# A change to a kernel

A Trainium2 kernel in raw Bass. Each change is traced through the code before it is run; then its result is given, and at the end why.

## The inputs

From the reference program:

~~~python
D_MODEL = 1024
BATCH = 1
SEQ = 512
DEPTH = 2
HEAD_DIM = 64
D_FF = 2816
D_PLE = 256
ATTN_Q_HEADS = 8
ATTN_KV_HEADS = 2
ATTN_GROUP = ATTN_Q_HEADS // ATTN_KV_HEADS
WINDOW = 128
ROPE_THETA = 500000.0
ROPE_DIM = HEAD_DIM // 4
MLSTM_HEADS = 4
MLSTM_CHUNK = 64
MLSTM_CONV = 4
GATE_CAP = 15.0
RWKV_HEADS = 4
RWKV_W_RANK = 64
RWKV_A_RANK = 64
RWKV_G_RANK = 128
RWKV_GN_EPS = 64e-5
NORM_EPS = 1e-6
NEG_INF = -1e30
ATTN_W = ATTN_Q_HEADS * HEAD_DIM
KV_W = ATTN_KV_HEADS * HEAD_DIM
MLSTM_W = MLSTM_HEADS * HEAD_DIM
RWKV_W = RWKV_HEADS * HEAD_DIM
D_MIX = ATTN_W + MLSTM_W + RWKV_W
ATTN_COLS = ATTN_W + 2 * KV_W
MLSTM_COLS = 4 * MLSTM_W + 2 * MLSTM_HEADS
RWKV_COLS = 3 * RWKV_W + RWKV_W_RANK + RWKV_A_RANK + RWKV_G_RANK
D_IN = ATTN_COLS + MLSTM_COLS + RWKV_COLS
DEPTH_2 = 1
N_HEADS_A = 8
N_KV_A = 2
GQA_GROUP = N_HEADS_A // N_KV_A
N_HEADS_B = 8
WIDTH_A = N_HEADS_A * HEAD_DIM
WIDTH_B = N_HEADS_B * HEAD_DIM
KV_WIDTH_A = N_KV_A * HEAD_DIM
CONV_WIDTH = 3
def setup_inputs(seed=0):
    out = dict(first_inputs(seed))
    for name, value in second_inputs(seed + 1).items():
        if name != "x":
            out[name + "_2"] = value
    return out
def setup_inputs(seed=0):
    import zlib
    import numpy as np
    out = dict(_drawn_inputs(seed))
    spreads = {}
    factors = {'attn_sinks': 6.024,
     'mlstm_i_bias': 8.0,
     'rwkv_k_k': 7.556,
     'rwkv_ln_b': 5.182,
     'ln_ffn2_post': 2.792,
     'ln_ple_pre': 3.942,
     'qa_norm_g_2': 8.0,
     'ka_norm_g_2': 8.0,
     'qb_norm_g_2': 6.523,
     'kb_norm_g_2': 8.0,
     'outa_norm_g_2': 4.639,
     'outb_norm_g_2': 4.156,
     'norm2_g_2': 3.239,
     'conv_b_2': 8.0}
    for name, (base, spread) in spreads.items():
        noise = np.random.default_rng([zlib.crc32(name.encode()), seed]).standard_normal(out[name].shape)
        drawn = base * np.exp(spread * noise) if base else spread * noise
        out[name] = __import__('jax').numpy.asarray(drawn.astype(out[name].dtype))
    for name, factor in factors.items():
        out[name] = (out[name] * factor).astype(out[name].dtype)
    return out
~~~

## The kernel

This version passes the check below. Parts that the changes do not touch are left out, as marked.

~~~python
from contextlib import ExitStack
import numpy as np
import concourse.bass as bass
from concourse import mybir
F32 = mybir.dt.float32
I32 = mybir.dt.int32
F32R = mybir.dt.float32r
ACT = mybir.ActivationFunctionType
ALU = mybir.AluOpType
AX = mybir.AxisListType.X
P = 128
S = 512
# ... lines 13 to 17 left out
DH = 64
NT = S // P
# ... lines 20 to 46 left out
MATS = ("ident", "ones", "halves", "swap", "strict_low", "strict_up", "incl_up", "causal")
# ... lines 48 to 54 left out
    def sb(self, name, shape, dt=F32):
        return self.ctx.enter_context(self.nc.sbuf_tensor(f"{self.name}_{name}", shape, dt))
# ... lines 57 to 59 left out
    def sem(self, name):
        s = self.sem_ctx.enter_context(self.nc.semaphore(f"{self.name}_{name}"))
        self.sems.append(s)
        return s
# ... lines 64 to 83 left out
        self.eng, self.sem, self.n = eng, sem, 0
# ... lines 85 to 111 left out
        self.n, self.slot, self.after, self.src = n, slot, after, src
# ... lines 113 to 158 left out
def products_down(nc, c, bank, n, x_hi, x_lo, first, final, halves=(0, 1)):
    W = c.W
    for i, (x, part) in enumerate(((x_hi, W.hi(n)), (x_hi, W.lo(n)), (x_lo, W.hi(n)))):
        for half in halves:
# ... lines 163 to 168 left out
    def __init__(self, c, t, post, half=False, bank=lambda n: 2 * n):
        self.c, self.t, self.post, self.half, self.bank = c, t, post, half, bank
# ... lines 171 to 238 left out
    def __init__(self, c, turn, srcs, slots, order, segments, before=None):
        self.c, self.turn, self.order, self.segments, self.before = c, turn, order, segments, before
        self.u0, self.tiles = len(c.W.units), len(srcs)
# ... lines 242 to 280 left out
    def tensor_row(self, pe, nc, k, operand, tiles, free=None):
# ... lines 282 to 411 left out
class Ffn(Up):
# ... lines 413 to 445 left out
    def scalar(self, act, nc):
        c, W = self.c, self.c.W
        W.hi_to(act, nc, self.u0 + EARLY)
        for n in range(UP):
# ... lines 450 to 457 left out
            else:
                act.wait_ge(c.product, self.f0 + q + 1)
                self.a.wait_free(act, q)
                nc.scalar.copy(self.a.hi(q), c.p[:, q % 2, :]).then_inc(c.act_hi, 1)
    def vector(self, dve, nc):
        c, W = self.c, self.c.W
        W.lo_to(dve, nc, self.u0 + EARLY)
        for n in range(UP):
# ... lines 466 to 468 left out
            if n % 2:
# ... lines 470 to 474 left out
                nc.vector.tensor_tensor(self.a.lo(q), c.p[:, q % 2, :], self.a.hi(q).bitcast(F32),
                                        ALU.subtract).then_inc(c.act_ready, 1)
    def end(self):
        return self.down.d0 + KF
class Proj(Up):
    def __init__(self, c, turn, w_in, tiles, gates, slots, order=IN_ORDER, segments=PAIRS, before=None):
# ... lines 481 to 492 left out
    def scalar(self, act, nc):
        c, W = self.c, self.c.W
        W.hi_to(act, nc, self.u0 + EARLY)
        for n in range(self.plain):
# ... lines 497 to 499 left out
            nc.scalar.copy(c.proj[:, n, :], c.ps[:, self.bank(n), :]).then_inc(c.stored, 1)
    def vector(self, dve, nc):
        self.c.W.lo_to(dve, nc, self.end())
class MixProj(Proj):
# ... lines 504 to 540 left out
        c, bank = self.c, self.c.ps[:, self.bank(n), :]
# ... lines 542 to 580 left out
    def vector_gates(self, dve, nc, n):
# ... lines 582 to 595 left out
        if n == GATE_T + 4:
# ... lines 597 to 599 left out
            nc.vector.tensor_tensor(low, low, run_max, ALU.subtract).then_inc(self.gate_rows, 1)
    def tokens_before(self, dve, nc, n):
        c, bank = self.c, self.c.ps[:, self.bank(n), :]
# ... lines 603 to 635 left out
class MixOut:
# ... lines 637 to 657 left out
    def scalar(self, act, nc):
        c = self.c
        for k in range(KD):
            nc.scalar.copy(self.hi(k), c.y[:, k, :]).then_inc(c.y_split, 1)
# ... lines 662 to 664 left out
    def vector(self, dve, nc):
        c = self.c
        for k in range(KD):
            dve.wait_ge(c.y_split, self.o0 + k + 1)
            nc.vector.tensor_tensor(self.lo(k), c.y[:, k, :], self.hi(k).bitcast(F32), ALU.subtract).then_inc(c.y_ready, 1)
# ... lines 670 to 774 left out
HEADS, GROUP, WIN = 8, 4, 128
ROPE_PARTNER = [(i + 8) % 16 + 16 * (i // 16) for i in range(32)]
AXIAL_PARTNER = [(i + 16) % 32 for i in range(32)]
class WindowAttention:
    SCALE = DH ** -0.5
    FIRST_BANK, SCORE_BANK, VALUE_BANK, TURN_BANK = 2, 4, 6, 7
    def __init__(self, st, c, proj, l, window_masks):
        self.st, self.c, self.proj, self.window_masks = st, c, proj, window_masks
        self.vec = c.vecs[:, l, :]
        self.masks = c.y[:, 4:6, :].rearrange("p a n -> p (a n)")[:, 0:3 * 2 * WIN].rearrange("p (a n) -> p a n", a=3)
        self.ident_r, self.ones_r = st.sb("ident_r", [P, P], F32R), st.sb("ones_r", [P, P], F32R)
        self.masks_r = st.sb("masks_r", [P, 3, 2 * WIN], F32R)
        self.turned_sin, self.rotated = st.sb("turned_sin", [P, S]), st.sb("rotated", [P, S])
        self.k_hi, self.k_lo = st.sb("k_hi", [P, 2, S], F32R), st.sb("k_lo", [P, 2, S], F32R)
# ... lines 789 to 791 left out
        self.top, self.neg_top = st.sb("top", [P, 2, NT]), st.sb("neg_top", [P, 2, NT], F32R)
        self.diag = st.sb("diag", [P, NT, P], F32R)
        self.sink_exp, self.share = st.sb("sink_exp", [P, 2, NT, 1]), st.sb("share", [P, 2, NT, 1])
        self.probs = st.sb("probs", [P, NT, 2 * WIN])
        self.o_tok = st.sb("o_tok", [P, NT, 2, DH])
        self.loaded, self.consts, self.ones_set = st.sem("loaded"), st.sem("consts"), st.sem("ones_set")
# ... lines 798 to 801 left out
        self.q_ready, self.rough, self.rough_read = st.sem("q_ready"), st.sem("rough"), st.sem("rough_read")
        self.tops, self.diag_ready, self.scored = st.sem("tops"), st.sem("diag_ready"), st.sem("scored")
        self.exps, self.sink_exps, self.pv_done = st.sem("exps"), st.sem("sink_exps"), st.sem("pv_done")
        self.summed, self.inverted, self.normed = st.sem("summed"), st.sem("inverted"), st.sem("normed")
# ... lines 806 to 814 left out
    def gpsimd(self, pool, nc):
# ... lines 816 to 818 left out
        nc.gpsimd.memset(self.v_tok[:, :, :, DH:DH + 1], 1.0).then_inc(self.ones_set, 1)
    def rough_scores(self, pe, nc, h):
# ... lines 821 to 824 left out
        if h == 0:
            pe.wait_ge(self.consts, 3)
        else:
            pe.wait_ge(self.rough_read, h)
# ... lines 829 to 837 left out
        m.then_inc(self.rough, 1)
    def scores(self, pe, nc, h):
# ... lines 840 to 842 left out
        for b in range(2):
# ... lines 844 to 846 left out
            for j in (2 * b, 2 * b + 1):
# ... lines 848 to 852 left out
                if j == 0:
                    pe.wait_ge(self.diag_ready, h + 1)
                m = nc.tensor.matmul(o, self.ones_r[:, :], self.diag[:, j:last, :], start=False, stop=(j % 2 == 1))
            m.then_inc(self.scored, 1)
    def values(self, pe, nc, h):
        c, g = self.c, h // GROUP
        pe.wait_ge(self.exps, 2 * (h + 1))
        if h:
            pe.wait_ge(self.normed, h)
        for n in range(NT):
            o = c.ps[:, self.VALUE_BANK, n * (DH + 1):(n + 1) * (DH + 1)]
            if n:
                nc.tensor.matmul(o, self.probs[:, n - 1, WIN:2 * WIN], self.v_tok[:, n - 1, g, :], start=True, stop=False)
            m = nc.tensor.matmul(o, self.probs[:, n, 0:WIN], self.v_tok[:, n, g, :], start=(n == 0), stop=True)
        m.then_inc(self.pv_done, 1)
    def turn_back(self, pe, nc, t):
        c = self.c
        pe.wait_ge(self.normed, 2 * t + 2)
# ... lines 871 to 873 left out
            m = nc.tensor.transpose(c.ps[:, self.TURN_BANK, n * P:(n + 1) * P], self.o_tok[:, n, :, :], c.mat["ident"])
        m.then_inc(self.transposed, 1)
    def tensor_after(self, pe, nc, n):
# ... lines 877 to 884 left out
        if n >= 6 and n % 2 == 0:
# ... lines 886 to 888 left out
            if h == 1:
                pe.wait_ge(self.v_copied, 1)
                pe.wait_ge(self.ones_set, 1)
# ... lines 892 to 900 left out
    def first_of_q(self, act, nc, h):
        act.wait_ge(self.roped, h // 2 + 2)
        if h >= 3:
            act.wait_ge(self.scored, 2 * (h - 2))
        half = self.half_of(h)
        nc.scalar.copy(self.q_both[half, h % 3, :], self.c.proj[half, AQ_T + h // 2, :]).then_inc(self.q_firsts, 1)
    def first_of_k(self, act, nc, g):
        for half in range(2):
            nc.scalar.copy(self.k_hi[self.half_of(half), g, :], self.c.proj[self.half_of(g), AK_T, :]).then_inc(self.k_firsts, 1)
    def exponents(self, act, nc, h):
        c = self.c
        act.wait_ge(self.tops, h + 1)
# ... lines 913 to 916 left out
        for b in range(2):
            act.wait_ge(self.scored, 2 * h + b + 1)
            if h:
                act.wait_ge(self.pv_done, h)
# ... lines 921 to 923 left out
    def copy_out(self, act, nc, t):
        act.wait_ge(self.transposed, t + 1)
        nc.scalar.copy(self.c.y[:, t, :], self.c.ps[:, self.TURN_BANK, :]).then_inc(self.out_copied, 1)
    def scalar_after(self, act, nc, n):
        c = self.c
        if n == 3:
            act.wait_ge(c.consts_loaded, 48)
            nc.scalar.copy(self.ident_r[:, :], c.mat["ident"]).then_inc(self.consts, 1)
            nc.scalar.copy(self.ones_r[:, :], c.mat["ones"]).then_inc(self.consts, 1)
        if n == 4:
            act.wait_ge(self.loaded, 16)
            nc.scalar.copy(self.masks_r[:, :, :], self.masks).then_inc(self.consts, 1)
# ... lines 936 to 968 left out
    def rest_of_k(self, dve, nc, g):
        half_of = self.half_of
        dve.wait_ge(self.k_firsts, 2 * (g + 1))
        for half in range(2):
            nc.vector.tensor_tensor(self.k_lo[half_of(half), g, :], self.c.proj[half_of(g), AK_T, :],
                                    self.k_hi[half_of(g), g, :].bitcast(F32), ALU.subtract).then_inc(self.k_ready, 1)
    def rest_of_q(self, dve, nc, h):
        half_of = self.half_of
        dve.wait_ge(self.q_firsts, h + 1)
        nc.vector.tensor_tensor(self.q_both[half_of(h + 1), h % 3, :], self.c.proj[half_of(h), AQ_T + h // 2, :],
                                self.q_both[half_of(h), h % 3, :].bitcast(F32), ALU.subtract).then_inc(self.q_ready, 1)
    def maxima(self, dve, nc, h):
        c = self.c
        dve.wait_ge(self.rough, h + 1)
        first = c.ps[:, self.FIRST_BANK:self.FIRST_BANK + 2, :].rearrange("p b (n k) -> p (b n) k", n=2)
        nc.vector.tensor_reduce(self.top[:, h % 2, :], first, AX, ALU.max).then_inc(self.rough_read, 1)
        dve.wait_ge(self.rough_read, h + 1)
# ... lines 986 to 989 left out
        nc.vector.tensor_scalar(self.neg_top[:, h % 2, :], self.top[:, h % 2, :], self.sinks[:, h:h + 1], -1.0, ALU.max,
                                ALU.mult).then_inc(self.tops, 1)
        dve.wait_ge(self.tops, h + 1)
        if h:
            dve.wait_ge(self.scored, 2 * h)
        nc.vector.tensor_tensor(self.diag[:, :, :], c.mat["ident"].unsqueeze(1).to_broadcast([P, NT, P]),
                                self.neg_top[:, h % 2, :].bitcast(F32).unsqueeze(2).to_broadcast([P, NT, P]),
                                ALU.mult).then_inc(self.diag_ready, 1)
    def normalise(self, dve, nc, h):
        c, t = self.c, h // 2
        dve.wait_ge(self.pv_done, h + 1)
        dve.wait_ge(self.sink_exps, h + 1)
        o = c.ps[:, self.VALUE_BANK, 0:NT * (DH + 1)].rearrange("p (n d) -> p n d", n=NT)
        nc.vector.tensor_tensor(self.share[:, h % 2, :, :], o[:, :, DH:DH + 1], self.sink_exp[:, h % 2, :, :],
                                ALU.add).then_inc(self.summed, 1)
        dve.wait_ge(self.summed, h + 1)
        nc.vector.reciprocal(self.share[:, h % 2, :, :], self.share[:, h % 2, :, :]).then_inc(self.inverted, 1)
        dve.wait_ge(self.inverted, h + 1)
        if t:
            dve.wait_ge(self.transposed, t)
        nc.vector.tensor_tensor(self.o_tok[:, :, h % 2, :], o[:, :, 0:DH],
                                self.share[:, h % 2, :, :].to_broadcast([P, NT, DH]), ALU.mult).then_inc(self.normed, 1)
# ... lines 1012 to 1038 left out
class RwkvFactors:
    BOUND_BANKS, SCORE_BANKS, VALUE_BANK = (2, 3), (4, 5), 6
    def __init__(self, st, c, proj, attention, l, loras, reset):
        self.st, self.c, self.proj, self.attention = st, c, proj, attention
# ... lines 1043 to 1082 left out
    def tensor_after(self, pe, nc, n):
        c, mix, attention = self.c, self.mix, self.attention
        if n == 11:
            pe.wait_ge(self.kk_squared, 2)
            pe.wait_ge(attention.normed, 2)
# ... lines 1088 to 1093 left out
        if n == 13:
            pe.wait_ge(self.up_loaded, 32)
            self.proj.wait_tile(pe, R_T + WA_AT)
            pe.wait_ge(attention.rough_read, 4)
# ... lines 1098 to 1108 left out
        if n == 15:
            pe.wait_ge(self.lora_in, 1)
            pe.wait_ge(attention.rough_read, 5)
# ... lines 1112 to 1114 left out
        if n == 17:
            pe.wait_ge(attention.rough_read, 6)
# ... lines 1117 to 1128 left out
    def scalar_after(self, act, nc, n):
# ... lines 1130 to 1137 left out
        if n == 12:
            act.wait_ge(self.kk_inverted, 1)
            for j in range(2):
                nc.scalar.copy(self.kk_wide[:, j, :, :, :],
                               self.kk_len[:, j, :, :].unsqueeze(3).to_broadcast([P, NT, 2, DH])).then_inc(self.kk_widened, 1)
# ... lines 1143 to 1170 left out
    def vector_after(self, dve, nc, n):
# ... lines 1172 to 1193 left out
        if n == 16:
            dve.wait_ge(self.up_loaded, 32)
            for j in range(2):
# ... lines 1197 to 1200 left out
                nc.vector.tensor_tensor(self.cum_prev[:, j, :], self.cum[:, j, :], self.cum_prev[:, j, :],
                                        ALU.subtract).then_inc(self.cum_ready, 1)
# ... lines 1203 to 1221 left out
def recurrence_stage(nc, c, l, selectors, loras, chunk_masks):
    with Stage(nc, c, f"rec{l}") as st:
# ... lines 1224 to 1244 left out
        var_root, normed, turned_back = st.sem("var_root"), st.sem("normed"), st.sem("turned_back")
# ... lines 1246 to 1266 left out
        half = lambda i: slice(DH * (i % 2), DH * (i % 2) + DH)
# ... lines 1268 to 1277 left out
        with nc.Block() as block:
            @block.sync
            def _(sp):
# ... lines 1281 to 1284 left out
            def _(pool):
# ... lines 1286 to 1290 left out
            def _(pe):
# ... lines 1292 to 1427 left out
                def turn_back(t):
                    pe.wait_ge(normed, t + 1)
# ... lines 1430 to 1482 left out
                        m = nc.tensor.transpose(c.ps[:, (MAX_BANK, SUM_BANK)[j], n * P:(n + 1) * P], hid[:, n, 2 * j:2 * j + 2, :], c.mat["ident"])
# ... lines 1484 to 1547 left out
            def _(act):
                def rows_of(t):
# ... lines 1550 to 1552 left out
                    nc.scalar.copy(tok[:, t % 3, QA:QB + 1:2, :], c.ps[:, ROW_BANKS[0], :]).then_inc(tok_ready, 1)
                    nc.scalar.copy(tok[:, t % 3, QK:QV + 1, :], c.ps[:, ROW_BANKS[1], :]).then_inc(tok_ready, 1)
                def powers(t, i):
                    act.wait_ge(squared, STEPS * t + i)
                    if i == STEPS:
                        nc.scalar.copy(power[:, i % 2, 0], by_head(quarter(SQ_BANK, 0))).then_inc(power_ready, 1)
                    else:
                        nc.scalar.copy(power[:, i % 2].rearrange("p o h n -> p (o h n)"), c.ps[:, SQ_BANK, :]).then_inc(power_ready, 1)
                def solution(t):
# ... lines 1562 to 1564 left out
                    nc.scalar.copy(X[:, t % 2].rearrange("p h o d -> p (h o d)"), c.ps[:, T_BANK, :]).then_inc(x_copied, 1)
                def steps_of_state(t):
                    for k in range(2):
# ... lines 1568 to 1570 left out
                        nc.scalar.copy(GH[:, t % 2, k].rearrange("p j n -> p (j n)"), quarter(ROW_BANKS[k], 0)).then_inc(gh_copied, 1)
# ... lines 1572 to 1603 left out
                nc.scalar.copy(run_hi, run_max).then_inc(run_first, 1)
                act.wait_ge(loaded, 48)
                nc.scalar.copy(select_r[:, :, :], select[:, :, :]).then_inc(run_first, 1)
# ... lines 1607 to 1610 left out
                for j in range(2):
                    act.wait_ge(gate_done, j + 1)
                    nc.scalar.copy(gate[:, j, :], c.ps[:, j, :]).then_inc(gate_ready, 1)
                act.wait_ge(u_turned, 1)
                nc.scalar.copy(u_col[:, :, :], c.ps[:, MAX_BANK, 0:NT * M_HEADS]).then_inc(u_copied, 1)
# ... lines 1616 to 1652 left out
            def _(dve):
# ... lines 1654 to 1722 left out
                def centre(t):
# ... lines 1724 to 1728 left out
                    nc.vector.scalar_tensor_tensor(out=y[:, :, :], in0=y_mean[:, :].unsqueeze(2).to_broadcast([P, R_HEADS, DH]),
# ... lines 1730 to 1733 left out
                def norm(t):
                    dve.wait_ge(var_root, t + 1)
                    ch.link(nc.vector.reciprocal(y_inv[:, :], y_var[:, :]))
                    nc.vector.tensor_tensor(y[:, :, :], y[:, :, :], y_inv[:, :].unsqueeze(2).to_broadcast([P, R_HEADS, DH]),
                                            ALU.mult).then_inc(normed, 1)
                def finish(t):
                    cols = slice(t * P, (t + 1) * P)
# ... lines 1741 to 1747 left out
                def exponent(h, s):
# ... lines 1749 to 1753 left out
                    nc.vector.tensor_scalar(weight[:, i % 2, 0:S - s * P], c.ps[:, MAX_BANK, s * P:S], col, col,
                                            ALU.max, ALU.subtract).then_inc(below_ready, 1)
                def weigh(h, s):
                    i = NT * h + s
                    dve.wait_ge(w_ready, i + 1)
                    ch.link(nc.vector.tensor_tensor(weight[:, i % 2, 0:P], weight[:, i % 2, 0:P], c.mat["causal"], ALU.mult))
# ... lines 1760 to 1765 left out
                def normalise(h):
                    dve.wait_ge(nd_done, h + 1)
                    dve.wait_ge(floored, 1)
                    o = c.ps[:, SUM_BANK, 0:NT * (DH + 1)].rearrange("p (n d) -> p n d", n=NT)
                    d = den[:, :, h:h + 1]
                    ch.link(nc.vector.tensor_scalar(d, o[:, :, DH:DH + 1], -1.0, None, ALU.mult))
                    ch.link(nc.vector.tensor_tensor(d, d, o[:, :, DH:DH + 1], ALU.max))
                    ch.link(nc.vector.tensor_tensor(d, d, floor_col[:, :, h:h + 1], ALU.max))
                    ch.link(nc.vector.reciprocal(d, d))
                    nc.vector.tensor_tensor(hid[:, :, h, :], o[:, :, 0:DH], d.to_broadcast([P, NT, DH]),
                                            ALU.mult).then_inc(hid_ready, 1)
# ... lines 1777 to 1779 left out
                def head_norm(j):
                    pair_of = slice(2 * j, 2 * j + 2)
# ... lines 1782 to 1784 left out
                    nc.vector.tensor_tensor(v, v, m_inv[:, :, pair_of].unsqueeze(3).to_broadcast([P, NT, 2, DH]),
# ... lines 1786 to 1796 left out
                nc.vector.tensor_tensor(run_lo, run_max, run_hi.bitcast(F32), ALU.subtract).then_inc(run_split, 1)
# ... lines 1798 to 1800 left out
                for t in range(NT):
                    more, h = t + 1 < NT, t
                    if t:
# ... lines 1804 to 1807 left out
                        normalise(h - 1)
# ... lines 1809 to 1847 left out
                norm(NT - 2)
                normalise(M_HEADS - 1)
                centre(NT - 1)
                sum_squares(M_HEADS - 1)
                finish(NT - 2)
                variance(NT - 1)
                head_norm(1)
                norm(NT - 1)
                head_out(1)
                finish(NT - 1)
# ... lines 1858 to 1863 stand in the diff
        g = h // GROUP
        return A_Q + h // 2, half(h), A_K, half(g), g, g
    b = h - HEADS
    return B_Q + b // 2, half(h), B_K + b // 2, half(h), HEADS // GROUP + b, HEADS // GROUP + b
NORM_A = [(A_Q + t, "qa") for t in range(4)] + [(A_K, "ka")]
NORM_B = [tile for t in range(4) for tile in ((B_Q + t, "qb"), (B_K + t, "kb"))]
def widen_head_factors(nc, c, wide, i):
    return nc.scalar.copy(wide[:, i % 2, :, :, :], c.head_inv[:, i, :, :].unsqueeze(3).to_broadcast([P, NT, 2, DH]))
def spread_head_factors(nc, c, bank, wide, i):
    for n in range(NT):
        m = nc.tensor.transpose(c.ps[:, bank, n * P:(n + 1) * P], wide[:, i % 2, n, :, :], c.mat["ident"])
    return m
class HeadNorm:
    SUM_BANK, SPREAD_BANKS, VALUE_BANKS = 4, (2, 3), (5, 2, 3, 6, 7)
    TILES, NA = NORM_A + NORM_B, len(NORM_A)
    def __init__(self, st, c, proj):
        self.c, self.proj = c, proj
# ... lines 1881 to 1885 left out
        self.normed, self.turned, self.roped = st.sem("normed"), st.sem("turned"), st.sem("roped")
        self.cos_done, self.sin_done, self.first_hi = st.sem("cos_done"), st.sem("sin_done"), st.sem("first_hi")
        self.v_turned, self.v_copied, self.ones_set = st.sem("v_turned"), st.sem("v_copied"), st.sem("ones_set")
# ... lines 1889 to 1892 left out
    def gpsimd(self, pool, nc):
        c = self.c
        pool.wait_ge(c.W.done, self.proj.u0 + EARLY)
        nc.gpsimd.memset(c.v_tok[:, :, :, DH:DH + 1], 1.0).then_inc(self.ones_set, 1)
        pool.wait_ge(self.ones_set, 1)
    def sums(self, pe, nc, i, count):
        c = self.c
        pe.wait_ge(self.squared, count + 1)
        for n in range(NT):
            at = (i * NT + n) * 2
            m = nc.tensor.matmul(c.ps[:, self.SUM_BANK, at:at + 2], self.sq[:, count % 2, n * P:(n + 1) * P],
                                 c.mats[:, MATS.index("halves"), 0:P:DH], start=True, stop=True)
        m.then_inc(self.summed, 1)
    def values_back(self, pe, nc, j):
        c, tile = self.c, A_V if j == 0 else B_V + j - 1
        self.wait_tile(pe, tile)
        for n in range(NT):
            m = nc.tensor.transpose(c.ps[:, self.VALUE_BANKS[j], n * P:(n + 1) * P], c.proj[:, tile, n * P:(n + 1) * P],
                                    c.mat["ident"])
        m.then_inc(self.v_turned, 1)
    def tensor_after(self, pe, nc, n):
# ... lines 1914 to 1921 left out
        if 8 <= n < 8 + self.NA:
            t = n - 8
            pe.wait_ge(self.widened, t + 1)
            if t >= 2:
                pe.wait_ge(self.normed, t - 1)
# ... lines 1927 to 1931 left out
        if n >= 16:
            if n == 16:
                pe.wait_ge(self.normed, self.NA)
# ... lines 1935 to 1948 left out
    def copy_values(self, act, nc, j):
        c = self.c
        act.wait_ge(self.v_turned, j + 1)
        nc.scalar.copy(c.v_tok[:, :, 2 * j:2 * j + 2, 0:DH],
# ... lines 1953 to 1982 left out
    def first_head_hi(self, act, nc):
        c, (q, q_rows, k, k_rows, _, _) = self.c, operands_of(0)
        act.wait_ge(self.roped, self.NA)
        for half in (slice(0, DH), slice(DH, P)):
            nc.scalar.copy(c.first_q[half, 0, :], c.proj[q_rows, q, :]).then_inc(self.first_hi, 1)
        nc.scalar.copy(c.first_k[k_rows, :], c.proj[k_rows, k, :]).then_inc(self.first_hi, 1)
    def first_head_lo(self, dve, nc):
        c, (q, q_rows, k, k_rows, _, _) = self.c, operands_of(0)
        other = slice(DH - k_rows.start, P - k_rows.start)
        dve.wait_ge(self.first_hi, 3)
        for half in (slice(0, DH), slice(DH, P)):
            nc.vector.tensor_tensor(c.first_q[half, 1, :], c.proj[q_rows, q, :], c.first_q[q_rows, 0, :].bitcast(F32),
                                    ALU.subtract)
        nc.vector.tensor_tensor(c.first_k[other, :], c.proj[k_rows, k, :], c.first_k[k_rows, :].bitcast(F32), ALU.subtract)
    def norm(self, dve, nc, t):
        c, (tile, gain) = self.c, self.TILES[t]
        dve.wait_ge(self.spread, t + 1)
        nc.vector.scalar_tensor_tensor(out=c.proj[:, tile, :], in0=c.proj[:, tile, :],
                                       scalar=c.vec2[:, VEC2[gain]:VEC2[gain] + 1], in1=c.ps[:, self.SPREAD_BANKS[t % 2], :],
                                       op0=ALU.mult, op1=ALU.mult).then_inc(self.normed, 1)
    def rotate(self, dve, nc, t):
        c = self.c
        dve.wait_ge(self.normed, t + 1)
# ... lines 2006 to 2032 left out
class SecondProj(Proj):
# ... lines 2034 to 2039 left out
    def tensor_with(self, pe, nc, head_norm):
        for n in range(SLOTS, self.tiles):
# ... lines 2042 to 2044 left out
    def scalar_with(self, act, nc, head_norm):
        c, W = self.c, self.c.W
        W.hi_to(act, nc, self.u0 + EARLY)
        for n in range(self.tiles):
            act.wait_ge(W.done, self.u0 + n + 1)
            nc.scalar.copy(c.proj[:, n, :], c.ps[:, self.bank(n), :]).then_inc(c.stored, 1)
            if n >= SLOTS:
                W.hi_to(act, nc, min(self.u0 + n + 3, self.end()))
            head_norm.scalar_after(act, nc, n)
        head_norm.scalar_end(act, nc)
    def vector_with(self, dve, nc, head_norm):
        W = self.c.W
        W.lo_to(dve, nc, self.u0 + EARLY)
        for n in range(SLOTS, self.tiles):
            W.lo_to(dve, nc, min(self.u0 + n + 3, self.end()))
            head_norm.vector_after(dve, nc, n)
# ... lines 2061 to 2069 stand in the diff
        wide = st.sb("wide", [P, 2, NT, 2, DH])
        st.keep_slot(OUT_SLOTS[0])
# ... lines 2072 to 2092 stand in the diff
            return parts[:, (h - HEADS) % 3, (NT - 1 - i) * P:(NT - 1 - i) * P + S]
        with nc.Block() as block:
            @block.sync
            def _(sp):
                for b in range(HEADS):
                    if b >= 2:
                        sp.wait_ge(bias_ready, b - 1)
# ... lines 2100 to 2113 stand in the diff
                        pe.wait_ge(rough_read, u - 1)
                    m = nc.tensor.matmul(c.ps[:, u % 2, :], q_hi_of(h)[:, i * P:(i + 1) * P], keys,
                                         start=True, stop=(h < HEADS))
                    if h >= HEADS:
# ... lines 2118 to 2148 stand in the diff
                        pe.wait_ge(out_copied, t)
                    pe.wait_ge(b_normed, min(2 * t + 4, HEADS))
# ... lines 2151 to 2159 stand in the diff
                            pe.wait_ge(out_copied, (h - 2) // 2)
                        if h:
                            pe.wait_ge(b_normed, h)
                        pe.wait_ge(widened, h + 1)
                        spread_head_factors(nc, c, 7, wide, len(NORM_A) + h).then_inc(spread, 1)
                    for i in range(NT):
# ... lines 2166 to 2181 stand in the diff
                    widen_head_factors(nc, c, wide, len(NORM_A) + b).then_inc(widened, 1)
                def copy_out(t):
                    act.wait_ge(transposed, t + 1)
                    nc.scalar.copy(c.y[:, t, :], c.ps[:, 7, :]).then_inc(out_copied, 1)
                def first_parts(h):
                    q, q_rows, k, k_rows, g, _ = operands_of(h)
                    if h >= HEADS:
                        act.wait_ge(b_normed, 2 * ((h - HEADS) // 2) + 2)
                    if h >= 3:
                        act.wait_ge(scored, NT * (h - 2))
                    for half in (slice(0, DH), slice(DH, P)):
                        nc.scalar.copy(q_hi[half, h % 3, :], c.proj[q_rows, q, :]).then_inc(firsts, 1)
                    if new_keys(h) is not None:
# ... lines 2195 to 2202 stand in the diff
                    if h + 2 < TOTAL:
                        first_parts(h + 2)
                    b = h + 2 - HEADS
                    if 0 <= b < HEADS:
                        act.wait_ge(loaded[b % 2], 16 * (b // 2 + 1))
                        if b >= 3:
                            act.wait_ge(scored, NT * (HEADS + b - 2))
                        nc.scalar.copy(bias_hi[:, b % 3, :], bias[:, b % 2, :]).then_inc(bias_hi_ready, 1)
                    for j in range(NT):
                        act.wait_ge(scored, NT * h + j + 1)
                        if h >= 2:
                            act.wait_ge(pv_done, h - 1)
                        nc.scalar.activation(probs[:, h % 2, j, :], c.ps[:, 2 + (NT * h + j) % 3, :], ACT.Exp,
                                             scale=DH ** -0.5).then_inc(exps, 1)
                    if h >= 3 and h % 2:
                        copy_out((h - 3) // 2)
                    if h == TOTAL - 3:
                        act.wait_ge(out_copied, 2)
                        following.first_hi(act, nc)
                copy_out(HEADS - 1)
            @block.vector
            def _(dve):
                def maximum(h, i):
# ... lines 2226 to 2240 stand in the diff
                    o = c.ps[:, 5 + h % 2, 0:NT * (DH + 1)].rearrange("p (n d) -> p n d", n=NT)
                    nc.vector.reciprocal(share[:, h % 2, :, :], o[:, :, DH:DH + 1]).then_inc(inverted, 1)
                    dve.wait_ge(inverted, h + 1)
                    if t >= 2:
                        dve.wait_ge(transposed, t - 1)
                    nc.vector.tensor_tensor(o_tok[:, t % 2, :, h % 2, :], o[:, :, 0:DH],
# ... lines 2247 to 2281 stand in the diff
                    if 0 <= b < HEADS:
# ... lines 2283 to 2288 stand in the diff
class SecondOut(MixOut):
    def __init__(self, c, turn, w_out):
        super().__init__(c, turn, w_out)
        self.first_done = c.y_count
        c.y_count += NT - 1
    def wait_first(self, eng, n):
        if n < NT - 1:
            eng.wait_ge(self.c.y_done, self.down.y0 + n + 1)
        else:
            eng.wait_ge(self.c.W.done, self.down.d0 + HT)
# ... lines 2299 to 2307 left out
    def scaled_lo(self, dve, nc, k):
        c = self.c
        dve.wait_ge(c.y_split, self.o0 + k + 1)
        nc.vector.scalar_tensor_tensor(out=self.lo(k), in0=c.y[:, k, :], scalar=c.vec2[:, VEC2["outa"] + k:VEC2["outa"] + k + 1],
                                       in1=self.hi(k).bitcast(F32), op0=ALU.mult, op1=ALU.subtract).then_inc(c.y_ready, 1)
# ... lines 2313 to 2327 left out
    def tensor(self, pe, nc):
# ... lines 2329 to 2335 left out
        for g in range(2):
            for n in range(NT):
                m = nc.tensor.matmul(c.ps[:, 7, g * NT + n:g * NT + n + 1], c.squares[:, g * HT, n * P:(n + 1) * P],
                                     c.mats[:, MATS.index("ones"), 0:1], start=True, stop=True)
# ... lines 2340 to 2405 left out
class ConvFfn(Ffn):
# ... lines 2407 to 2424 left out
    def scalar(self, act, nc):
        c, W = self.c, self.c.W
        def first_part(q):
            act.wait_ge(c.product, self.f0 + q + 1)
            self.a.wait_free(act, q)
            nc.scalar.copy(self.a.hi(q), c.conv[:, 2 * q % 4, :]).then_inc(c.act_hi, 1)
# ... lines 2431 to 2450 left out
    def vector(self, dve, nc):
# ... lines 2452 to 2465 left out
        def rest(q):
            dve.wait_ge(c.act_hi, self.f0 + q + 1)
            nc.vector.tensor_tensor(self.a.lo(q), c.conv[:, 2 * q % 4, :], self.a.hi(q).bitcast(F32),
                                    ALU.subtract).then_inc(c.act_ready, 1)
# ... lines 2470 to 2499 left out
def first_block(nc, c, start, ffn, proj, following, consts):
    with Stage(nc, c, "dense_start") as st:
        attention = WindowAttention(st, c, proj, 0, consts["window_masks"])
        factors = RwkvFactors(st, c, proj, attention, 0, consts["loras"], consts["reset"])
        with nc.Block() as block:
            @block.sync
            def _(sp):
# ... lines 2507 to 2515 left out
            def _(pool):
# ... lines 2517 to 2521 left out
            def _(pe):
# ... lines 2523 to 2530 left out
            def _(act):
# ... lines 2532 to 2539 left out
            def _(dve):
# ... lines 2541 to 2546 left out
def middle_block(nc, c, name, mixout, ffn2, ple, ffn1, proj, following, table=None, layer=0, consts=None):
    with Stage(nc, c, name) as st:
# ... lines 2549 to 2554 left out
        with nc.Block() as block:
            @block.sync
            def _(sp):
# ... lines 2558 to 2574 left out
            def _(pool):
# ... lines 2576 to 2582 left out
            def _(pe):
# ... lines 2584 to 2599 left out
            def _(act):
# ... lines 2601 to 2613 left out
            def _(dve):
# ... lines 2615 to 2626 left out
def last_block(nc, c, out2, conv, out):
    with Stage(nc, c, "dense_end") as st:
# ... lines 2629 to 2632 left out
        with nc.Block() as block:
            @block.sync
            def _(sp):
# ... lines 2636 to 2639 left out
            def _(pool):
                st.zero_stale()
            @block.tensor
            def _(pe):
# ... lines 2644 to 2649 left out
            def _(act):
# ... lines 2651 to 2653 left out
            def _(dve):
# ... lines 2655 to 2659 left out
    def sb(name, shape, dt=F32):
        return ctx.enter_context(nc.sbuf_tensor(name, shape, dt))
    c.ps = ctx.enter_context(nc.psum_tensor("ps", [P, 8, S], F32))
    c.x = sb("x", [P, NT, D])
    c.mats = sb("mats", [P, len(MATS), P])
    c.mat = {m: c.mats[:, i, :] for i, m in enumerate(MATS)}
# ... lines 2666 to 2674 left out
    c.proj = sb("proj", [P, KEPT_TILES + 8, S])
# ... lines 2676 to 2678 left out
    c.first_q = nc.alloc_sbuf_tensor_at("first_q", [P, 2, S], F32R, offset=rope_at)
# ... lines 2680 to 2696 left out
    def sem(name):
        s = ctx.enter_context(nc.semaphore(f"dense_{name}"))
        held.append(s)
        return s
# ... lines 2701 to 2717 left out
        sem, held = signals(nc, c, ctx)
# ... lines 2719 to 2721 left out
        ffn1, proj, mixout, ffn2, ple = [], [], [], [], []
# ... lines 2723 to 2868 left out
~~~

## The check

Each version is built for the chip and then run in the instruction-level simulator with its race detector on. The run must end, and the outputs must be finite and agree with the reference within bounds. A version can fail by a data race, a semaphore race, a deadlock, NaN or inf, wrong values, a read of memory that it has not written, or a refusal by the build. The simulator fills memory that was never written with NaN and refuses most reads of bytes that still belong to an earlier tile. The race detector takes semaphore waits and drains, with what follows from them, as order. Queue order serves between TensorE's matmuls and transposes, except in the row-tile case below; on another engine it does not order a compute instruction's write after an earlier compute instruction's read, whatever the distance. It also counts as data races, when nothing orders them, two engines on one PSUM bank and 32-partition quadrant, reads included; two matmuls from different row tiles of one tiling mode into one bank and quadrant; and two Pool instructions in which different Q7 cores both read or both write the same 16 partitions, the cores being counted from each operand's start partition. A wait on an engine's compute instruction covers its earlier compute instructions. Most reads of SBUF or PSUM bytes last written under another tensor's name are refused, padding included.

## Change 1, to the kernel above

~~~diff
--- before.py
+++ after.py
@@ -1858,6 +1858,7 @@
 SECOND_TILES = 18
 A_Q, A_K, A_V, B_Q, B_K, B_V = 0, 4, 5, 6, 10, 14
 SPAN = 2 * S - P
+TOP_ROWS = slice(DH, DH + NT)
 def operands_of(h):
     half = lambda i: slice(DH * (i % 2), DH * (i % 2) + DH)
     if h < HEADS:
@@ -2061,9 +2062,8 @@
 def full_attention_stage(nc, c, biases, following):
     TOTAL = 2 * HEADS
     with Stage(nc, c, "attn2") as st:
-        ident_r, ones_r = st.sb("ident_r", [P, P], F32R), st.sb("ones_r", [P, P], F32R)
+        ident_r = st.sb("ident_r", [P, P], F32R)
         bias = st.sb("bias", [P, 2, SPAN])
-        diag = st.sb("diag", [P, 2, NT, P], F32R)
         st.keep_slot(OPERANDS_AT)
         probs = st.sb("probs", [P, 2, NT, S])
         o_tok = st.sb("o_tok", [P, 2, NT, 2, DH])
@@ -2072,21 +2072,26 @@
         bias_hi, bias_lo = st.sb("bias_hi", [P, 3, SPAN], F32R), st.sb("bias_lo", [P, 3, SPAN], F32R)
         top, neg_top = st.sb("top", [P, 2, NT]), st.sb("neg_top", [P, 2, NT], F32R)
         share = st.sb("share", [P, 2, NT, 1])
+        k_hi = st.sb("k_hi", [TOP_ROWS.stop, 3, S], F32R)
         loaded = [st.sem(f"bias_loaded{b}") for b in range(2)]
         consts, bias_hi_ready, bias_ready = st.sem("consts"), st.sem("bias_hi_ready"), st.sem("bias_ready")
-        rough, rough_read, tops, diag_ready = st.sem("rough"), st.sem("rough_read"), st.sem("tops"), st.sem("diag_ready")
+        rough, rough_read, tops, tops_turned = st.sem("rough"), st.sem("rough_read"), st.sem("tops"), st.sem("tops_turned")
+        tops_ready, ones_set = st.sem("tops_ready"), st.sem("ones_set")
         scored, exps, pv_done, inverted, normed = st.sem("scored"), st.sem("exps"), st.sem("pv_done"), st.sem("inverted"), st.sem("normed")
         transposed, out_copied = st.sem("transposed"), st.sem("out_copied")
         widened, spread, b_normed = st.sem("widened"), st.sem("spread"), st.sem("b_normed")
-        q_hi, q_lo, k_both = (st.sb(n, [P, 3, S], F32R) for n in ("q_hi", "q_lo", "k_both"))
+        q_hi, q_rest, k_both = (st.sb(n, [P, 3, S], F32R) for n in ("q_hi", "q_rest", "k_both"))
         q_hi_of = lambda h: q_hi[:, h % 3, :] if h else c.first_q[:, 0, :]
-        q_lo_of = lambda h: q_lo[:, h % 3, :] if h else c.first_q[:, 1, :]
+        q_rest_of = lambda h: q_rest[:, h % 3, :] if h else c.first_q[:, 1, :]
         keys_of = lambda g: k_both[:, g % 3, :] if g else c.first_k[:, :]
         firsts, operands = st.sem("first_parts"), st.sem("operands")
         def new_keys(h):
             return operands_of(h)[4] if h == 0 or operands_of(h)[4] != operands_of(h - 1)[4] else None
-        def parts_by(h):
-            return 2 * h + operands_of(h)[4]
+        def firsts_by(h):
+            return 2 * h + 2 * operands_of(h)[4] + 1
+        def operands_by(h):
+            return h + operands_of(h)[4]
+        max_bank = lambda h: 5 + (h - 1) % 2
         def last_with_keys(g):
             return max(h for h in range(TOTAL) if operands_of(h)[4] == g)
         def bias_of(parts, h, i):
@@ -2100,14 +2105,17 @@
                     sp.dma_start(bias[:, b % 2, :], biases[b]).then_inc(loaded[b % 2], 16)
             @block.gpsimd
             def _(pool):
+                nc.gpsimd.memset(k_hi[TOP_ROWS, :, :].bitcast(F32), 1.0).then_inc(ones_set, 1)
                 st.zero_stale()
             @block.tensor
             def _(pe):
                 def rough_scores(h, i):
                     u, keys = NT * h + i, keys_of(operands_of(h)[4])
                     if i == 0 and h:
-                        pe.wait_ge(operands, parts_by(h))
+                        pe.wait_ge(operands, operands_by(h))
                     if i == 0:
+                        if h == HEADS:
+                            pe.wait_ge(consts, 1)
                         if h >= HEADS:
                             pe.wait_ge(bias_hi_ready, h - HEADS + 1)
                     if u >= 2:
@@ -2118,31 +2126,38 @@
                         m = nc.tensor.matmul(c.ps[:, u % 2, :], ident_r[:, :], bias_of(bias_hi, h, i), start=False, stop=True)
                     m.then_inc(rough, 1)
                 def scores(h, j):
-                    v = NT * h + j
-                    o, k = c.ps[:, 2 + v % 3, :], keys_of(operands_of(h)[4])[:, j * P:(j + 1) * P]
+                    v, g = NT * h + j, operands_of(h)[4]
+                    o, keys = c.ps[:, 2 + v % 3, :], slice(j * P, (j + 1) * P)
                     if v >= 3:
                         pe.wait_ge(exps, v - 2)
-                    nc.tensor.matmul(o, k, q_hi_of(h), start=True, stop=False)
-                    nc.tensor.matmul(o, k, q_lo_of(h), start=False, stop=False)
+                    nc.tensor.matmul(o, keys_of(g)[:, keys], q_hi_of(h), start=True, stop=False)
                     if h >= HEADS:
                         if j == 0:
                             pe.wait_ge(bias_ready, h - HEADS + 1)
                         nc.tensor.matmul(o, ident_r[:, :], bias_of(bias_hi, h, j), start=False, stop=False)
                         nc.tensor.matmul(o, ident_r[:, :], bias_of(bias_lo, h, j), start=False, stop=False)
                     if j == 0:
-                        pe.wait_ge(diag_ready, h + 1)
-                    nc.tensor.matmul(o, ones_r[:, :], diag[:, h % 2, :, :], start=False, stop=True).then_inc(scored, 1)
-                def values(h):
+                        pe.wait_ge(tops_ready, h + 1)
+                        if h == 0:
+                            pe.wait_ge(ones_set, 1)
+                    nc.tensor.matmul(o, k_hi[:, g % 3, keys], q_rest_of(h)[0:TOP_ROWS.stop, :], start=False,
+                                     stop=True).then_inc(scored, 1)
+                def turn_tops(h):
+                    pe.wait_ge(tops, h + 1)
+                    nc.tensor.transpose(c.ps[0:NT, max_bank(h), S - P:S], neg_top[:, h % 2, :].bitcast(F32),
+                                        c.mat["ident"]).then_inc(tops_turned, 1)
+                def values(h, tiles):
                     v = operands_of(h)[5]
                     pe.wait_ge(exps, NT * (h + 1))
                     if h >= 2:
                         pe.wait_ge(normed, h - 1)
-                    for n in range(NT):
+                    for n in tiles:
                         at = n * (DH + 1)
                         for j in range(NT):
                             m = nc.tensor.matmul(c.ps[:, 5 + h % 2, at:at + DH + 1], probs[:, h % 2, j, n * P:(n + 1) * P],
                                                  c.v_tok[:, j, v, :], start=(j == 0), stop=(j == NT - 1))
-                    m.then_inc(pv_done, 1)
+                    if n == NT - 1:
+                        m.then_inc(pv_done, 1)
                 def turn_back(t):
                     pe.wait_ge(normed, 2 * t + 2)
                     if t:
@@ -2151,9 +2166,9 @@
                     for n in range(NT):
                         m = nc.tensor.transpose(c.ps[:, 7, n * P:(n + 1) * P], o_tok[:, t % 2, n, :, :], c.mat["ident"])
                     m.then_inc(transposed, 1)
-                pe.wait_ge(consts, 2)
                 for i in range(NT):
                     rough_scores(0, i)
+                turn_tops(0)
                 for h in range(TOTAL):
                     if h < HEADS:
                         if h >= 4:
@@ -2166,16 +2181,18 @@
                         if h + 1 < TOTAL:
                             rough_scores(h + 1, i)
                         scores(h, i)
+                    if h:
+                        values(h - 1, range(NT // 2))
+                    if h + 1 < TOTAL:
+                        turn_tops(h + 1)
+                    if h:
+                        values(h - 1, range(NT // 2, NT))
                     if h >= 3 and h % 2:
                         turn_back((h - 3) // 2)
-                    if h:
-                        values(h - 1)
-                values(TOTAL - 1)
+                values(TOTAL - 1, range(NT))
                 turn_back(HEADS - 1)
             @block.scalar
             def _(act):
-                nc.scalar.copy(ident_r[:, :], c.mat["ident"]).then_inc(consts, 1)
-                nc.scalar.copy(ones_r[:, :], c.mat["ones"]).then_inc(consts, 1)
                 def widen(b):
                     if b >= 2:
                         act.wait_ge(spread, b - 1)
@@ -2195,8 +2212,12 @@
                         if g >= 3:
                             act.wait_ge(scored, NT * (last_with_keys(g - 3) + 1))
                         nc.scalar.copy(k_both[k_rows, g % 3, :], c.proj[k_rows, k, :]).then_inc(firsts, 1)
+                        nc.scalar.copy(k_hi[0:DH, g % 3, :], c.proj[k_rows, k, :]).then_inc(firsts, 1)
+                _, _, k, k_rows, _, _ = operands_of(0)
+                nc.scalar.copy(k_hi[0:DH, 0, :], c.proj[k_rows, k, :]).then_inc(firsts, 1)
                 first_parts(1)
                 widen(0)
+                nc.scalar.copy(ident_r[:, :], c.mat["ident"]).then_inc(consts, 1)
                 for h in range(TOTAL):
                     if h + 1 < HEADS:
                         widen(h + 1)
@@ -2226,15 +2247,17 @@
                     u = NT * h + i
                     dve.wait_ge(rough, u + 1)
                     nc.vector.tensor_reduce(top[:, h % 2, i:i + 1], c.ps[:, u % 2, :], AX, ALU.max).then_inc(rough_read, 1)
-                def diagonal(h):
+                def lowered(h):
                     dve.wait_ge(rough_read, NT * (h + 1))
+                    if h >= 2:
+                        dve.wait_ge(tops_turned, h - 1)
                     nc.vector.tensor_scalar(neg_top[:, h % 2, :], top[:, h % 2, :], -1.0, None, ALU.mult).then_inc(tops, 1)
-                    dve.wait_ge(tops, h + 1)
-                    if h >= 2:
-                        dve.wait_ge(scored, NT * (h - 1))
-                    nc.vector.tensor_tensor(diag[:, h % 2, :, :], c.mat["ident"].unsqueeze(1).to_broadcast([P, NT, P]),
-                                            neg_top[:, h % 2, :].bitcast(F32).unsqueeze(2).to_broadcast([P, NT, P]),
-                                            ALU.mult).then_inc(diag_ready, 1)
+                def top_rows(h):
+                    dve.wait_ge(tops_turned, h + 1)
+                    nc.vector.tensor_tensor(q_rest_of(h)[TOP_ROWS, :].rearrange("p (n q) -> p n q", n=NT),
+                                            c.ps[0:NT, max_bank(h), S - P:S].unsqueeze(1).to_broadcast([NT, NT, P]),
+                                            c.mats[0:NT, MATS.index("ident"), 0:NT].unsqueeze(2).to_broadcast([NT, NT, P]),
+                                            ALU.mult).then_inc(tops_ready, 1)
                 def normalise(h):
                     t = h // 2
                     dve.wait_ge(pv_done, h + 1)
@@ -2247,35 +2270,33 @@
                                             share[:, h % 2, :, :].to_broadcast([P, NT, DH]), ALU.mult).then_inc(normed, 1)
                 def rests(h):
                     q, q_rows, k, k_rows, g, _ = operands_of(h)
-                    dve.wait_ge(firsts, parts_by(h))
-                    for half in (slice(0, DH), slice(DH, P)):
-                        nc.vector.tensor_tensor(q_lo[half, h % 3, :], c.proj[q_rows, q, :], q_hi[q_rows, h % 3, :].bitcast(F32),
-                                                ALU.subtract).then_inc(operands, 1)
+                    dve.wait_ge(firsts, firsts_by(h))
+                    nc.vector.tensor_tensor(q_rest[0:DH, h % 3, :], c.proj[q_rows, q, :], q_hi[q_rows, h % 3, :].bitcast(F32),
+                                            ALU.subtract).then_inc(operands, 1)
                     if new_keys(h) is not None:
                         other = slice(DH - k_rows.start, P - k_rows.start)
                         nc.vector.tensor_tensor(k_both[other, g % 3, :], c.proj[k_rows, k, :],
                                                 k_both[k_rows, g % 3, :].bitcast(F32), ALU.subtract).then_inc(operands, 1)
                 for i in range(NT):
                     maximum(0, i)
-                diagonal(0)
+                lowered(0)
                 rests(1)
+                top_rows(0)
                 for h in range(TOTAL):
+                    if h + 1 < TOTAL:
+                        for i in range(NT):
+                            maximum(h + 1, i)
+                        lowered(h + 1)
+                    if h >= 2:
+                        normalise(h - 2)
                     if h < HEADS:
                         tile, gain = NORM_B[h]
                         dve.wait_ge(spread, h + 1)
                         nc.vector.scalar_tensor_tensor(out=c.proj[:, tile, :], in0=c.proj[:, tile, :],
                                                        scalar=c.vec2[:, VEC2[gain]:VEC2[gain] + 1], in1=c.ps[:, 7, :],
                                                        op0=ALU.mult, op1=ALU.mult).then_inc(b_normed, 1)
-                    for i in range(NT):
-                        if h + 1 < TOTAL:
-                            maximum(h + 1, i)
-                        if i == 1:
-                            if h >= 2:
-                                normalise(h - 2)
-                            if h + 2 < TOTAL:
-                                rests(h + 2)
-                    if h + 1 < TOTAL:
-                        diagonal(h + 1)
+                    if h + 2 < TOTAL:
+                        rests(h + 2)
                     if h == TOTAL - 2:
                         following.first_lo(dve, nc)
                     b = h + 2 - HEADS
@@ -2283,6 +2304,8 @@
                         dve.wait_ge(bias_hi_ready, b + 1)
                         nc.vector.tensor_tensor(bias_lo[:, b % 3, :], bias[:, b % 2, :], bias_hi[:, b % 3, :].bitcast(F32),
                                                 ALU.subtract).then_inc(bias_ready, 1)
+                    if h + 1 < TOTAL:
+                        top_rows(h + 1)
                 normalise(TOTAL - 2)
                 normalise(TOTAL - 1)
 HT = KD // 2
~~~

### Trace

1. The diff, in order:
- `TOP_ROWS = slice(DH, DH + NT)` is 64:68.
- `ones_r` and `diag` go; `ident_r` stays.
- New `k_hi` [68, 3, S] F32R. `q_lo` becomes `q_rest`. `diag_ready` gives way to `tops_turned`, `tops_ready`, `ones_set`. `parts_by` splits into `firsts_by` and `operands_by`. `max_bank(h)` is `5 + (h - 1) % 2`.
- Pool: memset of `k_hi[64:68]` to 1.0.
- TensorE: `scores` ends with a K=68 matmul; `turn_tops` transposes into columns 384:512 of bank 5 or 6; `values` is split in halves; `turn_back` moves after it.
- ScalarE: `k_hi` copies, and the `ident_r` copy later.
- VectorE: `lowered` and `top_rows` replace `diagonal`; all four maxima and `lowered(h+1)` now come before `normalise(h-2)`.

2. Does the new algebra hold? `top_rows` writes row 64+p, block n, as turned[p, q] times ident[p, n], so row 64+n is nonzero only in block n. `k_hi` rows 64:68 are 1.0, so the last matmul adds k_hi·q_lo plus the negated top of each query. The k_lo·q_lo term is dropped; it is the product of two remainders, so it is tiny. Values hold.

3. Are shapes and operands legal? `top_rows`: output [4, 4, 128], `in0` [4, 128] unsqueezed to [4, 1, 128], `in1` [4, 4] to [4, 4, 1]; one PSUM input and one SBUF input, both from partition 0. In `rests`, `c.proj[q_rows]` and `q_hi[q_rows]` start in one quadrant. The transpose takes [128, 4] to `c.ps[0:NT, ..., S - P:S]`, 4 by 128, against a 128 by 128 identity. Values use columns 0:260 of that bank, so bytes do not overlap.

4. Do the counts fit? `firsts_by(1)` = 3: one head-0 `k_hi` copy plus two q copies. `firsts_by(8)`, g=2: 16+4+1 = 21; heads 1..8 give 16, groups 1 and 2 give 4, head 0 gives 1. `operands_by(8)` = 10: eight rests and two key rests. Both agree.

5. Is `k_hi` slot 0 written before `scores(0, 0)` reads it? `rests(1)` waits `firsts_by(1)` = 3, which covers the head-0 copy, and `top_rows(0)` follows on VectorE. TensorE waits `tops_ready` ≥ 1 and `ones_set` ≥ 1, which closes it. For h=0, `c.first_q[:, 1, :]` rows 0:64 come from `first_head_lo`, and rows 64:68 are rewritten by `top_rows(0)`.

6. Slot reuse of `q_rest` and `k_hi`: `first_parts(h)` waits `scored >= NT * (h - 2)`, so head h-3 is finished with slot h % 3; `rests(h)` and then `top_rows(h)` follow through `firsts`. `k_hi` copies sit under `act.wait_ge(scored, NT * (last_with_keys(g - 3) + 1))`. Both are ordered. `ident_r` is first read at h=8 after `pe.wait_ge(consts, 1)`.

7. Deadlock? `turn_tops(h+1)` needs `lowered(h+1)`, which needs `rough_scores(h+1, ...)`, issued earlier in the same TensorE trip. `lowered(h+1)` comes before `normalise(h-2)`, whose `pv_done` ≥ h-1 came from TensorE's trip h-1. `top_rows(h+1)` needs `tops_turned` from trip h and releases `scores(h+1, 0)` in trip h+1. At h=8 the ScalarE bias copy waits `scored` ≥ 32, met in trip 7. No cycle.

8. Now the banks. `values(h)` writes bank `5 + h % 2`; `max_bank(h+1)` is `5 + h % 2`. Trips by hand:
- Before the loop: `turn_tops(0)` in bank 6.
- h=0: `turn_tops(1)` in bank 5.
- h=1: `values(0)` in bank 5, `turn_tops(2)` in bank 6. `top_rows(1)` finished with bank 5 before `scores(1, 0)`, by `tops_ready` ≥ 2; `top_rows(0)` finished with bank 6 likewise.
- h=2: `values(1)` in bank 6, `turn_tops(3)` in bank 5, where `values(0)` lies until `normalise(0)` has read it.

9. What orders `normalise(0)`'s reads before `turn_tops(3)`? On VectorE, trip 2 runs `maximum(3, 0..3)`, `lowered(3)` (which increments `tops` to 4), and only then `normalise(h - 2)` = `normalise(0)`. It reads `c.ps[:, 5 + h % 2, ...]`, bank 5, on all partitions, in the reciprocal and again in the multiply. `turn_tops(3)` waits only `pe.wait_ge(tops, h + 1)` = 4, which is reached before `normalise(0)` begins.

10. Could another TensorE wait up to there cover it?
- `b_normed` ≥ 2 at the head of trip 2 comes from VectorE trip 1.
- `widened` ≥ 3 comes from ScalarE, whose `widen` waits `spread`, a TensorE signal.
- `rough_scores(3, 3)`, u=15, waits `rough_read` ≥ 14, a maximum ahead of `normalise(0)`.
- `scores(2, 0)` waits `tops_ready` ≥ 3, from the end of VectorE trip 1.
- `scores(2, 3)` waits `exps` ≥ 9; ScalarE's head-2 exponents wait `pv_done` ≥ 1 and `scored`, both from TensorE.
- `values(1, ...)` waits `exps` ≥ 8; its `normed` wait needs h ≥ 2 and does not run.
- `turn_back(0)` first runs at h=3.

None follows `normalise(0)`. In the reverse direction, `normalise(0)` waits `pv_done` ≥ 1, already met in trip 1. Neither side is ordered.

11. Do disjoint columns save it? The Trainium skill's PSUM page says TensorE writing while VectorE reads one bank × 32-partition quadrant raises a collision even at disjoint columns. The transpose writes partitions 0:4 and `normalise` reads 0:128, so quadrant 0 is shared. In a middle trip, h=9, `values(8)` waits `normed` ≥ 7, which covers `normalise(6)` only, while `turn_tops(10)` takes bank 6 and `normalise(7)` reads bank 6. At h=14, the last with a turn, `turn_tops(15)` and `normalise(12)` share bank 5. Every trip from 2 to 14 has the gap.

12. Remaining: the Pool memset precedes `st.zero_stale()` without a wait. The memset starts at partition 64, so its core is counted as 0; the body of `zero_stale` is left out, so nothing is concluded.

13. Weighing: algebra, counts, slot reuse and progress hold. The certain fault is the missing order between `normalise(h-2)` and `turn_tops(h+1)` in one PSUM bank and quadrant, first at h=2 in bank 5. The forecast is that the race detector reports a PSUM conflict between TensorE and VectorE.

Verdict before the run: it fails with a data race (chance of passing: 7 in 100).

### Result

The version failed with a data race.

~~~text
PsumBankConflict: PSUM bank conflict (core 0): PE WRITE(ps) and the earlier DVE READ(ps) both use PSUM bank 5, partitions 0-31, and nothing orders them: the earlier instruction is DVE instruction #1507 and engine PE is only synchronized with DVE instructions through #1506.
Prior Instruction I-22577 : DVE Reciprocal wait:S[attn2_pv_done]>=1 out=[dt.float32@attn2_share_set:[[8, 128], [1, 4]]] in=[dt.float32@ps_set+2624:[[4096, 128], [65, 4]]]  update:S[attn2_inverted]++1
Current Instruction I-21404 :  PE Matmult wait:S[attn2_tops]>=4 out=[dt.float32@ps_set+2944:[[4096, 4], [1, 128]]] in=[dt.float32@mats_set:[[1024, 128], [1, 128]], dt.float32@attn2_neg_top_set+4:[[8, 128], [1, 4]]] start_tensor_calc=True stop_tensor_calc=True is_transpose=True tile_size=(128, 32) tile_position=(0, 0)  update:S[attn2_tops_turned]++1
~~~

## Trying a fix

Step 9 found this. TensorE's transpose in `turn_tops(3)`, waiting `tops` >= 4, meets the reciprocal of `normalise(0)`, DVE #1507, in bank 5, partitions 0-31. TensorE is synchronized only through #1506. `turn_tops(h)` lacks `normed` >= h - 2 from h = 3, covering step 11's later trips too.

~~~diff
--- before.py
+++ after.py
@@ -2145,4 +2145,6 @@
                 def turn_tops(h):
                     pe.wait_ge(tops, h + 1)
+                    if h >= 3:
+                        pe.wait_ge(normed, h - 2)
                     nc.tensor.transpose(c.ps[0:NT, max_bank(h), S - P:S], neg_top[:, h % 2, :].bitcast(F32),
                                         c.mat["ident"]).then_inc(tops_turned, 1)
~~~

`normed` >= h - 2 puts both PSUM reads of `normalise(h - 3)` before the transpose into their bank. No cycle follows: that normalise needs `pv_done` from TensorE's previous trip and an older `transposed`, and `lowered(h)` stands before it. `top_rows(h)` still releases the next scores. What remains is a fault hidden by the first, chiefly the Pool memset from partition 64 followed by the left-out body of `zero_stale`, or something in `following`. Chance of passing: 84 in 100.

The patched version read memory that it had not written, or went out of bounds.

~~~text
RuntimeError: Attempt to read data for sbuf tensor attn2_k_both (id: 172) accessed memory that's potentially conflicting with
  - y_57 (line 2702, 
~~~

### A second try, on top of the first

The run shows the first fault gone and a hidden one exposed. Its cut message says a read of `attn2_k_both` finds bytes of `y_57`. The change took 4608 bytes (`ones_r` 512, `diag` 4096) from ahead of `keep_slot(OPERANDS_AT)` and put 6144 bytes of `k_hi` behind `keep_slot(OUT_SLOTS[0])`, ahead of `k_both`, which likely pushes `k_both` into the fixed place of `c.y`; `copy_out(0)` writes `c.y` in trip 3 while `k_both` is live. The added `k_hi` set it off. Moved whole, it exceeds the freed 4608 bytes; two slots, 4096 bytes, fit and restore the later addresses. The copy for head h must then follow the exponents of head h - 2, since its slot is read until `scores(h - 2, 3)`; waiting in `first_parts` would deadlock.

~~~diff
--- before.py
+++ after.py
@@ -2065,4 +2065,5 @@
         ident_r = st.sb("ident_r", [P, P], F32R)
         bias = st.sb("bias", [P, 2, SPAN])
+        k_hi = st.sb("k_hi", [TOP_ROWS.stop, 2, S], F32R)
         st.keep_slot(OPERANDS_AT)
         probs = st.sb("probs", [P, 2, NT, S])
@@ -2073,5 +2074,4 @@
         top, neg_top = st.sb("top", [P, 2, NT]), st.sb("neg_top", [P, 2, NT], F32R)
         share = st.sb("share", [P, 2, NT, 1])
-        k_hi = st.sb("k_hi", [TOP_ROWS.stop, 3, S], F32R)
         loaded = [st.sem(f"bias_loaded{b}") for b in range(2)]
         consts, bias_hi_ready, bias_ready = st.sem("consts"), st.sem("bias_hi_ready"), st.sem("bias_ready")
@@ -2141,5 +2141,5 @@
                         if h == 0:
                             pe.wait_ge(ones_set, 1)
-                    nc.tensor.matmul(o, k_hi[:, g % 3, keys], q_rest_of(h)[0:TOP_ROWS.stop, :], start=False,
+                    nc.tensor.matmul(o, k_hi[:, g % 2, keys], q_rest_of(h)[0:TOP_ROWS.stop, :], start=False,
                                      stop=True).then_inc(scored, 1)
                 def turn_tops(h):
@@ -2215,5 +2215,10 @@
                             act.wait_ge(scored, NT * (last_with_keys(g - 3) + 1))
                         nc.scalar.copy(k_both[k_rows, g % 3, :], c.proj[k_rows, k, :]).then_inc(firsts, 1)
-                        nc.scalar.copy(k_hi[0:DH, g % 3, :], c.proj[k_rows, k, :]).then_inc(firsts, 1)
+                def first_keys(h):
+                    _, _, k, k_rows, g, _ = operands_of(h)
+                    if new_keys(h) is not None:
+                        if g >= 2:
+                            act.wait_ge(scored, NT * (last_with_keys(g - 2) + 1))
+                        nc.scalar.copy(k_hi[0:DH, g % 2, :], c.proj[k_rows, k, :]).then_inc(firsts, 1)
                 _, _, k, k_rows, _, _ = operands_of(0)
                 nc.scalar.copy(k_hi[0:DH, 0, :], c.proj[k_rows, k, :]).then_inc(firsts, 1)
@@ -2238,4 +2243,6 @@
                         nc.scalar.activation(probs[:, h % 2, j, :], c.ps[:, 2 + (NT * h + j) % 3, :], ACT.Exp,
                                              scale=DH ** -0.5).then_inc(exps, 1)
+                    if h + 2 < TOTAL:
+                        first_keys(h + 2)
                     if h >= 3 and h % 2:
                         copy_out((h - 3) // 2)
~~~

The first region now holds 512 + 7168 + 4096 = 11776 bytes against 12288 before the change, and the later region returns to its old size. `firsts_by` keeps its counts, since each key copy precedes the next `first_parts`. `rests(h)` now waits past the exponents of head h - 2, whose scores need only VectorE's earlier work, so no cycle is seen. The left-out `keep_slot` and `zero_stale` are the risks, along with later faults in `following`. Chance of passing: 80 in 100.

The patched version passed the check.

The run confirms both repairs together; `normed` alone removed the bank conflict in the first try, and the patched version was not run on a chip. It cures both faults. Given up are `k_hi`'s third slot and its copy's head start over the exponents. "its slot is read until `scores(h - 2, 3)`" holds only from h = 9: h = 4 has no earlier reader, h = 8 waits for head 3. `rests(h)` waits past the exponents of head h - 2 only for a head with new keys, h = 4 and h = 8 to 15; for the others `firsts_by(h)` is met before them. The layout behind `keep_slot` was a guess at left-out lines.

## Why change 1 failed

Two rules decide. The Trainium skill's PSUM page requires order per bank and quadrant, whichever columns are used. Before change 1, TensorE wrote banks 5 and 6 in this stage only in `values`, from h = 2 on behind `pe.wait_ge(normed, h - 1)`, and `diagonal` used no PSUM.

The second fault falls under the check's refusal to read bytes last written under another tensor's name. SBUF freed in one stretch between kept slots does not pay for a tensor allocated in another. Before the change, the stretch behind `st.keep_slot(OUT_SLOTS[0])` had no `k_hi`. That the stretch then ran into `c.y` is likely, since the placing lines are left out; the passing run agrees with it.

On a chip, an overlap of the first pair would raise `PSUM_COLLISION` and mostly return wrong data to the reader, by that page. Whether the two overlap in time was not run.

The trace in hindsight. Steps 9, 10 and 11 decided the first failure.

Step 7 has a false detail: "At h=8 the ScalarE bias copy waits `scored` ≥ 32". There b = 2, and the bias copy waits on `scored` only when b >= 3. Its first such wait is at h = 9, for 4·(8 + 3 - 2) = 36, met in TensorE's trip 8. The 32 belongs to `first_parts(10)`. The no-cycle conclusion stands.

No step counted SBUF space. Step 1 lists `ones_r` and `diag` as gone and `k_hi` as new, but not that they lie in different stretches, and the weighing in step 13 leaves space out. The first failing run stopped in trip 2, before `copy_out(0)` in trip 3, so if that copy is the write that `k_both` ran into, this second fault could not show there.

Step 12 left `zero_stale` open. The patched version keeps the memset and `st.zero_stale()` without a wait between them and passes, so the check found no race there.

To carry over. When a small transpose is put into spare columns of a PSUM bank that another engine still reads, check that its wait covers the last reader of that bank and quadrant; a semaphore raised earlier on the reader's queue does not cover it. When a tensor replaces others in SBUF, also count the bytes of each stretch between kept slots, not only the total.
